# Rework of the final RMS norm: per-half squares on the scalar engine during the gate loop, with the row factor moved to the vector engine

A Trainium2 kernel in raw Bass, reviewed for correctness before it was run.

## The reference

~~~python
import jax, jax.numpy as jnp
from jax import lax
import numpy as np
D_MODEL = 1024
BATCH = 1
SEQ = 512
DEPTH = 1
PLE_DIM = 256
D_MIX = D_MODEL
CONV_CH = D_MIX // 2
CONV_GROUPS = 8
CONV_WIDTH = 31
ATTN_WIDTH = D_MIX - CONV_CH
HEAD_DIM = 64
N_HEADS = ATTN_WIDTH // HEAD_DIM
ROT_DIM = HEAD_DIM // 4
ROPE_THETA = 500000.0
MOBA_BLOCK = 256
MOBA_TOPK = 3
Q_CHUNK = 16
N_GROUPS = 4
EXPERTS_PER_GROUP = 8
N_EXPERTS = N_GROUPS * EXPERTS_PER_GROUP
TOPK_IN_GROUP = 2
D_EXPERT = D_MODEL // 4
IN_COLS = 2 * CONV_CH + 3 * ATTN_WIDTH
EPS = 1e-6
kernel_name = 'hymba_conformer_moba_hmoe_block'
def rms_norm(x, g):
    xf = x.astype(jnp.float32)
    y = xf * lax.rsqrt(jnp.mean(xf * xf, axis=-1, keepdims=True) + EPS)
    return (y * g.astype(jnp.float32)).astype(x.dtype)
def layer_norm(x, g, b):
    xf = x.astype(jnp.float32)
    mu = jnp.mean(xf, axis=-1, keepdims=True)
    var = jnp.mean(jnp.square(xf - mu), axis=-1, keepdims=True)
    y = (xf - mu) * lax.rsqrt(var + EPS) * g.astype(jnp.float32) + b.astype(jnp.float32)
    return y.astype(x.dtype)
def rope_tables(seq):
    pos = jnp.arange(seq, dtype=jnp.float32)
    inv_freq = jnp.power(jnp.float32(ROPE_THETA), -jnp.arange(0, ROT_DIM, 2, dtype=jnp.float32) / ROT_DIM)
    ang = pos[:, None] * inv_freq[None, :]
    return jnp.cos(ang), jnp.sin(ang)
def partial_rope(t, cos, sin):
    half = ROT_DIM // 2
    tf = t.astype(jnp.float32)
    t1 = tf[..., :half]
    t2 = tf[..., half:ROT_DIM]
    out = jnp.concatenate([t1 * cos - t2 * sin, t2 * cos + t1 * sin, tf[..., ROT_DIM:]], axis=-1)
    return out.astype(t.dtype)
def conformer_conv(a, gate, w_dw, b_dw, ln_g, ln_b):
    u = a * jax.nn.sigmoid(gate)
    kern = w_dw[:, None, :].astype(u.dtype)
    y = lax.conv_general_dilated(u, kern, window_strides=(1,), padding=[(CONV_WIDTH - 1, 0)],
                                 dimension_numbers=('NWC', 'WIO', 'NWC'),
                                 feature_group_count=CONV_CH)
    y = y + b_dw.astype(y.dtype)
    y = layer_norm(y, ln_g, ln_b)
    return jax.nn.silu(y)
def moba_attention(q, k, v):
    B, H, S, dh = q.shape
    nb = -(-S // MOBA_BLOCK)
    s_pad = nb * MOBA_BLOCK
    pad = s_pad - S
    padw = ((0, 0), (0, 0), (0, pad), (0, 0))
    qp, kp, vp = jnp.pad(q, padw), jnp.pad(k, padw), jnp.pad(v, padw)
    kb = kp.reshape(B, H, nb, MOBA_BLOCK, dh)
    vb = vp.reshape(B, H, nb, MOBA_BLOCK, dh)
    neg = jnp.finfo(jnp.float32).min
    k_mean = jnp.mean(kb.astype(jnp.float32), axis=3)
    q_blk = jnp.arange(s_pad) // MOBA_BLOCK
    gate = jnp.einsum('bhsd,bhnd->bhsn', qp.astype(jnp.float32), k_mean)
    past = jnp.arange(nb)[None, :] < q_blk[:, None]
    gate = jnp.where(past, gate, neg)
    n_sel = min(MOBA_TOPK, nb)
    _, sel = lax.top_k(gate, n_sel)
    sel_valid = sel < q_blk[:, None]
    n_chunks = s_pad // Q_CHUNK
    q_c = jnp.moveaxis(qp.reshape(B, H, n_chunks, Q_CHUNK, dh), 2, 0)
    sel_c = jnp.moveaxis(sel.reshape(B, H, n_chunks, Q_CHUNK, n_sel), 2, 0)
    val_c = jnp.moveaxis(sel_valid.reshape(B, H, n_chunks, Q_CHUNK, n_sel), 2, 0)
    scale = HEAD_DIM ** -0.5
    gather_blocks = jax.vmap(jax.vmap(lambda blocks, idx: blocks[idx]))
    q_off = jnp.arange(Q_CHUNK)
    k_off = jnp.arange(MOBA_BLOCK)
    def attend_chunk(args):
        c, qc, selc, validc = args
        start = c * Q_CHUNK
        blk = start // MOBA_BLOCK
        in_blk = start % MOBA_BLOCK + q_off
        k_sel = gather_blocks(kb, selc).astype(jnp.float32)
        v_sel = gather_blocks(vb, selc).astype(jnp.float32)
        k_own = lax.dynamic_index_in_dim(kb, blk, axis=2, keepdims=False).astype(jnp.float32)
        v_own = lax.dynamic_index_in_dim(vb, blk, axis=2, keepdims=False).astype(jnp.float32)
        qf = qc.astype(jnp.float32) * scale
        s_sel = jnp.einsum('bhqd,bhqnkd->bhqnk', qf, k_sel)
        s_sel = jnp.where(validc[..., None], s_sel, neg).reshape(B, H, Q_CHUNK, n_sel * MOBA_BLOCK)
        s_own = jnp.einsum('bhqd,bhkd->bhqk', qf, k_own)
        s_own = jnp.where(k_off[None, :] <= in_blk[:, None], s_own, neg)
        probs = jax.nn.softmax(jnp.concatenate([s_sel, s_own], axis=-1), axis=-1)
        p_sel = probs[..., :n_sel * MOBA_BLOCK].reshape(B, H, Q_CHUNK, n_sel, MOBA_BLOCK)
        p_own = probs[..., n_sel * MOBA_BLOCK:]
        out = (jnp.einsum('bhqnk,bhqnkd->bhqd', p_sel, v_sel)
               + jnp.einsum('bhqk,bhkd->bhqd', p_own, v_own))
        return out.astype(qc.dtype)
    out = lax.map(attend_chunk, (jnp.arange(n_chunks), q_c, sel_c, val_c))
    out = jnp.moveaxis(out, 0, 2).reshape(B, H, s_pad, dh)
    return out[:, :, :S]
def hier_moe(h, w_group, b_group, w_erouter, b_erouter, w_gate, w_up, w_down):
    hf = h.astype(jnp.float32)
    g_logits = hf @ w_group.astype(jnp.float32) + b_group.astype(jnp.float32)
    g_probs = jax.nn.softmax(g_logits, axis=-1)
    g_idx = jnp.argmax(g_logits, axis=-1)
    g_w = jnp.take_along_axis(g_probs, g_idx[..., None], axis=-1)
    e_all = jnp.einsum('bsd,gde->bsge', hf, w_erouter.astype(jnp.float32)) + b_erouter.astype(jnp.float32)
    e_logits = jnp.take_along_axis(e_all, g_idx[..., None, None], axis=2)[:, :, 0]
    top_vals, top_idx = lax.top_k(e_logits, TOPK_IN_GROUP)
    top_w = jax.nn.softmax(top_vals, axis=-1) * g_w
    expert_id = g_idx[..., None] * EXPERTS_PER_GROUP + top_idx
    gates = jnp.sum(jax.nn.one_hot(expert_id, N_EXPERTS, dtype=jnp.float32) * top_w[..., None], axis=-2)
    y = jnp.zeros(h.shape, jnp.float32)
    for e in range(N_EXPERTS):
        hid = jax.nn.silu(h @ w_gate[e]) * (h @ w_up[e])
        y = y + gates[..., e:e + 1] * (hid @ w_down[e]).astype(jnp.float32)
    return y.astype(h.dtype)
def setup_inputs(seed: int = 0) -> dict:
    key = jax.random.key(seed)
    ks = jax.random.split(key, 24)
    f32 = jnp.float32
    nrm = lambda k, shape, s: jax.random.normal(k, shape, f32) * s
    L = DEPTH
    return {
        'x': nrm(ks[0], (BATCH, SEQ, D_MODEL), 1.0),
        'p': nrm(ks[1], (DEPTH, BATCH, SEQ, PLE_DIM), 1.0),
        'g_mix': 1.0 + nrm(ks[2], (L, D_MODEL), 0.02),
        'w_in': nrm(ks[3], (L, D_MODEL, IN_COLS), D_MODEL ** -0.5),
        'w_dw': nrm(ks[4], (L, CONV_WIDTH, CONV_CH), CONV_WIDTH ** -0.5),
        'b_dw': nrm(ks[5], (L, CONV_CH), 0.02),
        'conv_ln_g': 1.0 + nrm(ks[6], (L, CONV_CH), 0.02),
        'conv_ln_b': nrm(ks[7], (L, CONV_CH), 0.02),
        'beta_conv': 1.0 + nrm(ks[8], (L, CONV_CH), 0.02),
        'beta_attn': 1.0 + nrm(ks[9], (L, ATTN_WIDTH), 0.02),
        'w_out': nrm(ks[10], (L, D_MIX, D_MODEL), D_MIX ** -0.5),
        'g_ffn': 1.0 + nrm(ks[11], (L, D_MODEL), 0.02),
        'w_group': nrm(ks[12], (L, D_MODEL, N_GROUPS), D_MODEL ** -0.5),
        'b_group': nrm(ks[13], (L, N_GROUPS), 0.01),
        'w_erouter': nrm(ks[14], (L, N_GROUPS, D_MODEL, EXPERTS_PER_GROUP), D_MODEL ** -0.5),
        'b_erouter': nrm(ks[15], (L, N_GROUPS, EXPERTS_PER_GROUP), 0.01),
        'w_gate': nrm(ks[16], (L, N_EXPERTS, D_MODEL, D_EXPERT), D_MODEL ** -0.5),
        'w_up': nrm(ks[17], (L, N_EXPERTS, D_MODEL, D_EXPERT), D_MODEL ** -0.5),
        'w_down': nrm(ks[18], (L, N_EXPERTS, D_EXPERT, D_MODEL), D_EXPERT ** -0.5),
        'g_ple': 1.0 + nrm(ks[19], (L, D_MODEL), 0.02),
        'w_ple_gate': nrm(ks[20], (L, D_MODEL, D_MODEL), D_MODEL ** -0.5),
        'b_ple_gate': nrm(ks[21], (L, D_MODEL), 0.02),
        'w_ple_proj': nrm(ks[22], (L, PLE_DIM, D_MODEL), PLE_DIM ** -0.5),
        'g_final': 1.0 + nrm(ks[23], (D_MODEL,), 0.02),
    }
def reference(x, p, g_mix, w_in, w_dw, b_dw, conv_ln_g, conv_ln_b, beta_conv, beta_attn, w_out,
              g_ffn, w_group, b_group, w_erouter, b_erouter, w_gate, w_up, w_down,
              g_ple, w_ple_gate, b_ple_gate, w_ple_proj, g_final):
    B, S, _ = x.shape
    cos, sin = rope_tables(S)
    splits = [CONV_CH, 2 * CONV_CH, 2 * CONV_CH + ATTN_WIDTH, 2 * CONV_CH + 2 * ATTN_WIDTH]
    to_heads = lambda t: t.reshape(B, S, N_HEADS, HEAD_DIM).transpose(0, 2, 1, 3)
    for i in range(DEPTH):
        h = rms_norm(x, g_mix[i])
        proj = h @ w_in[i]
        c_val, c_gate, q, k, v = jnp.split(proj, splits, axis=-1)
        conv_out = conformer_conv(c_val, c_gate, w_dw[i], b_dw[i], conv_ln_g[i], conv_ln_b[i])
        q = partial_rope(to_heads(q), cos, sin)
        k = partial_rope(to_heads(k), cos, sin)
        attn = moba_attention(q, k, to_heads(v))
        attn = attn.transpose(0, 2, 1, 3).reshape(B, S, ATTN_WIDTH)
        mixed = jnp.concatenate([rms_norm(conv_out, beta_conv[i]), rms_norm(attn, beta_attn[i])], axis=-1)
        x = x + mixed @ w_out[i]
        x = x + hier_moe(rms_norm(x, g_ffn[i]), w_group[i], b_group[i], w_erouter[i], b_erouter[i],
                         w_gate[i], w_up[i], w_down[i])
        gate = jax.nn.sigmoid(rms_norm(x, g_ple[i]) @ w_ple_gate[i] + b_ple_gate[i])
        x = x + (p[i] @ w_ple_proj[i]) * gate
    return rms_norm(x, g_final)
_drawn_inputs = setup_inputs
def setup_inputs(seed=0):
    import zlib
    import numpy as np
    out = dict(_drawn_inputs(seed))
    spreads = {}
    factors = {'conv_ln_g': 10.525,
     'conv_ln_b': 11.102,
     'beta_conv': 11.3,
     'beta_attn': 10.546,
     'b_group': 31.334,
     'b_erouter': 34.079,
     'g_ple': 64.0,
     'b_ple_gate': 64.0,
     'g_final': 8.495,
     'g_ffn': 4.983}
    for name, (base, spread) in spreads.items():
        noise = np.random.default_rng([zlib.crc32(name.encode()), seed]).standard_normal(out[name].shape)
        drawn = base * np.exp(spread * noise) if base else spread * noise
        out[name] = __import__('jax').numpy.asarray(drawn.astype(out[name].dtype))
    for name, factor in factors.items():
        out[name] = (out[name] * factor).astype(out[name].dtype)
    return out
~~~

## The kernel before

This version passed the check below.

Parts that the change does not touch are left out, as marked.

~~~python
from contextlib import ExitStack
import concourse.bass as bass
import concourse.mybir as mybir
import numpy as np
F32 = mybir.dt.float32
F32R = mybir.dt.float32r
I32 = mybir.dt.int32
ALU = mybir.AluOpType
ACT = mybir.ActivationFunctionType
AX = mybir.AxisListType
P = 128
D = 1024
S = 512
TT = S // P
DK = D // P
CH = 512
CM = CH // P
NH = 8
DH = 64
TAPS = 31
GLU2, GLU3, TURN, EARLY = 20, 34, 57, 71
TAPS_BY = (78, 85, 92, 99) + tuple(range(100, 112))
EPS = 1e-6
NG, NE, EG = 4, 32, 8
NR = NG + NE
F = 256
FK = F // P
CAP = 64
PAIRS = NE // 2
MOST = PAIRS + 2 * S // CAP
HALVES = MOST // 2
LISTS = MOST + 2
STEPS = S // CAP - 1
PD = 256
PK = PD // P
NOWHERE = 4 * S
ROOTS = 3 * TT + 2
FAR = 3.0e38
ROT, THETA = 16, 500000.0
C_ID, C_UP, C_ROT, C_IOTA = 0, P, 2 * P, 3 * P
C_MASK = 4 * P
C_COS = C_MASK + S
C_SIN = C_COS + S
C_RANK = C_SIN + S
C_SIDE = C_RANK + NE
C_GRP = C_SIDE + NE
C_TOK = C_GRP + NG
C_ROW = C_TOK + 2 * TT
C_THR = C_ROW + 2 * TT
C_TWO = C_THR + STEPS
C_EPS = C_TWO + HALVES
C_END = C_EPS + 1
PM = TAPS + 4
Q_BETA = CM * PM
Q_MIX, Q_FFN, Q_PLE = Q_BETA + CM, Q_BETA + CM + DK, Q_BETA + CM + 2 * DK
Q_RB = Q_BETA + CM + 3 * DK
Q_END = Q_RB + 1
def constants():
# ... lines 59 to 78 left out
    c[:, C_TOK:C_TOK + 2 * TT] = NOWHERE - np.tile(tok, (1, 2))
    c[:, C_ROW:C_ROW + 2 * TT] = NOWHERE - np.concatenate([tok, tok + S], axis=1)
    c[:, C_THR:C_THR + STEPS] = CAP * np.arange(1, STEPS + 1)
    c[:, C_TWO:C_TWO + HALVES] = 2 * np.arange(HALVES)
    c[:, C_EPS] = EPS
    return c
class Banks:
# ... lines 86 to 141 left out
            banks.use(("x2", t, kh), 2 * (t % 2) + kh)
    for q in range(2 * TT):
        banks.use(("pgate", q), 4 + q % 4)
def build(nc, x, w_in, w_out, w_r, w_gate, w_up, w_down, w_pg, w_pp, pT, b_pg, g_final, prm, cst, out):
    ctx = ExitStack()
    with ctx:
        def sb(name, shape, dt=F32):
            return ctx.enter_context(nc.sbuf_tensor(name, shape, dt))
        def over(name, start, lo, k, n):
            return nc.alloc_sbuf_tensor_at(name, [P, k, n], F32R, offset=start + 4 * lo)
        def sem(name):
            return ctx.enter_context(nc.semaphore(name))
        rows_d = nc.dram_tensor("rows_d", [S, D], F32).ap()
        y_d = nc.dram_tensor("y_d", [2 * S, D], F32).ap()
        bias_d = nc.dram_tensor("bias_d", [NR, 1], F32).ap()
        xs_start = nc.sbuf_base + 31
        xs_start -= xs_start % 32
        xs = sb("xs", [P, TT, D])
        mix_start = nc.sbuf_base + 32 - 1
        mix_start -= mix_start % 32
        mix = sb("mix", [P, 2 * CM * S])
        wring = sb("wring", [P, 2, 2, 3 * 2048])
        wring_start = nc.sbuf_base - 4 * 24576
        arena = sb("arena", [P, 14592])
        arena_start = nc.sbuf_base - 4 * 14592
        c = sb("c", [P, C_END])
        ones = sb("ones", [P, P])
        pr = sb("pr", [P, Q_END])
        wr = sb("wr", [P, DK, NR])
        lnr = sb("lnr", [P, S])
        mean_w = sb("mean_w", [P, P])
        sq = sb("sq", [P, 4, TT])
        ss = sb("ss", [P, 4, TT])
        rs = sb("rs", [P, 4, TT])
        gss = sb("gss", [P, 2, TT])
        grs = sb("grs", [P, 2, TT])
        nmax = sb("nmax", [P, 2, 2])
        psum_p = sb("psum_p", [P, 2, 2])
        pinv = sb("pinv", [P, 2, 2])
        lg = sb("lg", [P, TT, NR])
        rt = sb("rt", [P, 8, TT, NE])
        hot = sb("hot", [P, 2, TT, NE])
        sm = sb("sm", [P, 8, TT])
        by8 = sb("by8", [P, 7, 2 * TT])
        gw = sb("gw", [P, 2, TT])
        beyond = sb("beyond", [P, NE])
        scan = sb("scan", [P, 3, PAIRS // 2 + PAIRS])
        ofpair = sb("ofpair", [P, 2, MOST])
        fewer = sb("fewer", [P, HALVES + 1])
        halves = sb("halves", [1, 2], I32)
        first = sb("first", [1, PAIRS], I32)
        pass_of = sb("pass_of", [1, 2, MOST], I32)
        tlist = sb("tlist", [P, 2, LISTS], I32)
        tcur = sb("tcur", [P, 2], I32)
        ycur = sb("ycur", [P, 2], I32)
        def ar(lo, n):
            return arena[:, lo:lo + n]
        ident = c[:, C_ID:C_ID + P]
        bias_row = lnr[:, 0:NR]
        mixc = mix[:, 0:CM * S].rearrange("p (m t) -> p m t", m=CM)
        mixa = mix[:, CM * S:2 * CM * S].rearrange("p (m t) -> p m t", m=CM)
        plep = mix[:, :].rearrange("p (t n) -> p t n", t=TT)
        hT = ar(0, DK * S).rearrange("p (k t) -> p k t", k=DK)
        probT = ar(6144, 2 * 2 * S).rearrange("p (b h k) -> p b h k", b=2, h=2)
        xg = ar(0, 2 * D).rearrange("p (b n) -> p b n", b=2)
        xgT = ar(2048, 2 * D).rearrange("p (b k t) -> p b k t", b=2, k=DK)
        qT = ar(4096, CM * S).rearrange("p (m t) -> p m t", m=CM)
        xn = ar(4096, TT * D).rearrange("p (t k n) -> p t k n", t=TT, k=DK)
        xn_rows = ar(4096, TT * D).rearrange("p (t n) -> p t n", t=TT)
        yb = ar(4096, 2 * D).rearrange("p (b n) -> p b n", b=2)
        sil = ar(6144, 2 * F).rearrange("p (b n) -> p b n", b=2)
        hid = ar(6656, 2 * F).rearrange("p (b k n) -> p b k n", b=2, k=FK)
        hidT = ar(7168, 2 * F).rearrange("p (b k t) -> p b k t", b=2, k=FK)
        kT = ar(8192, CM * S).rearrange("p (m t) -> p m t", m=CM)
        wpp = ar(8192, PK * D).rearrange("p (k n) -> p k n", k=PK)
        vr = ar(10240, TT * CH).rearrange("p (t n) -> p t n", t=TT)
        pTs = ar(10240, PK * S).rearrange("p (k t) -> p k t", k=PK)
        onehot = ar(11264, 2 * TT * P).rearrange("p (j n) -> p j n", j=2 * TT)
        U = S + TAPS - 1
        u = ar(12288, CM * U).rearrange("p (m t) -> p m t", m=CM)
        sqa = qT
        sqc = ar(12288, CM * S).rearrange("p (m t) -> p m t", m=CM)
        free = 12288 + D
        cmp8 = ar(free, 2 * TT * LISTS).rearrange("p (j g) -> p j g", j=2 * TT)
        passhot = ar(free + 2 * TT * LISTS, 2 * TT * LISTS).rearrange("p (j g) -> p j g", j=2 * TT)
        numhot = ar(free + 4 * TT * LISTS, 4 * TT * LISTS).rearrange("p (j a g) -> p j a g", j=2 * TT, a=2)
        ended = ar(12288, MOST * PAIRS).rearrange("p (n g) -> p n g", n=MOST)
        sg = mixa
        rows16 = [mixa[:, 2 * g, :] for g in range(2)]
        rows_sin = [mixa[:, 2 * g + 1, :] for g in range(2)]
        junk0 = mix[:, 0:D]
        junk = ar(12288, D)
        flat = [wring[:, s].rearrange("p a n -> p (a n)") for s in range(2)]
        win = [flat[i // 3][:, (i % 3) * 4096:(i % 3 + 1) * 4096].rearrange("p (k n) -> p k n", k=DK)
# ... lines 236 to 251 left out
        yg = flat[1][:, 0:8 * D].rearrange("p (j n) -> p j n", j=8)
        gfin = flat[1][:, 8 * D:9 * D]
        brow = flat[1][:, 9 * D:10 * D]
        sgate = flat[1][:, 10 * D:12 * D].rearrange("p (b n) -> p b n", b=4)
# ... lines 256 to 262 left out
        pb = [ctx.enter_context(nc.psum_tensor(f"bank{i}", [P, 512], F32)) for i in range(8)]
# ... lines 264 to 282 left out
        bias_loaded = sem("bias_loaded")
        last_loaded = sem("last_loaded")
        pads_set = sem("pads_set")
        root_ready = sem("root_ready")
# ... lines 287 to 298 left out
        z_ready = sem("z_ready")
        silu_ready = sem("silu_ready")
        osq_ready = sem("osq_ready")
        wo_hi_ready = [sem(f"wo_hi_ready{w}") for w in range(2)]
        wo_lo_ready = [sem(f"wo_lo_ready{w}") for w in range(2)]
        mix_hi_ready = [sem(f"mix_hi_ready{w}") for w in range(2)]
        mix_lo_ready = [sem(f"mix_lo_ready{w}") for w in range(2)]
        exp_ready = sem("exp_ready")
        pinv_ready = sem("pinv_ready")
        prob_ready = sem("prob_ready")
        sqa_ready = sem("sqa_ready")
        attended = sem("attended")
        rs_ready = sem("rs_ready")
        rows_stored = sem("rows_stored")
        rstep = sem("rstep")
        exp_in = sem("exp_in")
        exp_out = sem("exp_out")
        chosen = sem("chosen")
        list_in = sem("list_in")
        list_ready = sem("list_ready")
        list_full = sem("list_full")
        plan_ready = sem("plan_ready")
        up_loaded = [sem(f"up_loaded{s}") for s in range(2)]
        dn_loaded = [sem(f"dn_loaded{s}") for s in range(2)]
        up_ready, dn_ready = sem("up_ready"), sem("dn_ready")
        sp_go = sem("sp_go")
        pool_go = sem("pool_go")
        tcur_ready = sem("tcur_ready")
        ycur_ready = sem("ycur_ready")
        gathered = [sem(f"gathered{s}") for s in range(2)]
        xgT_full = sem("xgT_full")
        xgT_ready = sem("xgT_ready")
        up_done = sem("up_done")
        sil_ready = sem("sil_ready")
        hid_ready = sem("hid_ready")
        hidT_full = sem("hidT_full")
        hidT_ready = sem("hidT_ready")
        down_done = sem("down_done")
        ya_ready, yd_ready = sem("ya_ready"), sem("yd_ready")
        y_stored = [sem(f"y_stored{s}") for s in range(2)]
        yg_loaded = [sem(f"yg_loaded{j}") for j in range(2 * TT)]
        x2_ready = sem("x2_ready")
        whi_ready, wlo_ready = sem("whi_ready"), sem("wlo_ready")
        xhi_ready = sem("xhi_ready")
        gated = sem("gated")
        x3_ready = sem("x3_ready")
        o_ready = sem("o_ready")
        out_stored = sem("out_stored")
        def wait(eng, s, v):
            if not isinstance(v, int) or v > 0:
                eng.wait_ge(s, v)
        def number(eng, ap, least, most):
            return eng.value_load(ap, min_val=least, max_val=most)
        def all_passes(eng, one):
            for s in range(2):
                one(s, s, 0)
            eng.wait_ge(plan_ready, 1)
            half = number(eng, halves[0:1, 0:1], PAIRS // 2, HALVES)
            with eng.Fori(1, half) as i:
                for s in range(2):
                    one(2 * i + s, s, i)
            return half
        block = ctx.enter_context(nc.Block())
        @block.sync
        def _(sp):
            for t in range(TT):
                sp.dma_start(xs[:, t, :], x[t * P:(t + 1) * P, :]).then_inc(x_loaded[t], 16)
            w_in_k = w_in.rearrange("(p k) n -> p k n", k=DK)
            for i in (0, 1, 2, 4):
                sp.dma_start(win[i], w_in_k[:, :, i * 512:(i + 1) * 512]).then_inc(win_loaded[i], 16)
            banks.wait_full(sp, ("val", CM - 1))
            sp.dma_start(win[3], w_in_k[:, :, 3 * 512:4 * 512]).then_inc(win_loaded[3], 16)
            def take_rows(g):
                if g == 0:
                    banks.wait_emptied(sp, ("val", CM - 1))
                for j in range(4):
                    banks.wait_emptied(sp, ("raw", 4 * g + j))
                    for hh in range(2):
                        sp.dma_start(rows16[g][32 * j + ROT * hh:32 * j + ROT * (hh + 1), :],
                                     raw_to(4 * g + j)[hh * DH:hh * DH + ROT, :]).then_inc(rows_taken[g], 16)
            def put_rows(g):
                sp.wait_ge(turned, 2 * g + 2)
                for j in range(4):
                    for hh in range(2):
                        sp.dma_start(raw_to(4 * g + j)[hh * DH:hh * DH + ROT, :],
                                     rows16[g][32 * j + ROT * hh:32 * j + ROT * (hh + 1), :]).then_inc(rows_back[g], 16)
            take_rows(0)
            put_rows(0)
            sp.wait_ge(prm_loaded, 32)
            sp.dma_start(bias_d, pr[0:NR, Q_RB:Q_RB + 1]).then_inc(rbias_stored, 16)
            banks.wait_full(sp, ("v", TT - 1))
# ... lines 390 to 393 left out
            banks.wait_full(sp, ("raw", 7))
            sp.dma_start(xs[:], x.rearrange("(t p) n -> p t n", p=P)).then_inc(x_again, 16)
            put_rows(1)
            def load_up(s, g, a):
# ... lines 398 to 462 left out
            sp.dma_start(brow, b_pg.rearrange("a n -> (a n)").partition_broadcast(P)).then_inc(bias_loaded, 16)
            sp.dma_start(gfin, g_final.partition_broadcast(P)).then_inc(last_loaded, 16)
            for q in range(2 * TT):
                t, cols = q // 2, slice(q % 2 * 512, (q % 2 + 1) * 512)
                sp.wait_ge(o_ready, q + 1)
                sp.dma_start(out[t * P:(t + 1) * P, cols], xn_rows[:, t, cols]).then_inc(out_stored, 16)
            sp.wait_ge(out_stored, 16 * 2 * TT)
        @block.gpsimd
        def _(pool):
            for m in range(CM):
                cols = slice(m * P, (m + 1) * P)
                for j in range(2):
                    pool.wait_ge(win_hi_ready[j], m + 1)
                    pool.tensor_tensor(win_lo[j][:, :, cols], win[j][:, :, cols], win_hi[j][:, :, cols].bitcast(F32),
                                       ALU.subtract).then_inc(win_lo_ready[j], 1)
            def split_mix(w, whole, m):
# ... lines 479 to 491 left out
            for t in range(TT):
                pool.wait_ge(xn_ready, TT + t + 1)
                pool.dma_start(rows_d[t * P:(t + 1) * P, :], xn_rows[:, t, :]).then_inc(rows_stored, 16)
            pool.wait_ge(rows_stored, 16 * TT)
            def gather(n, s, h):
# ... lines 497 to 532 left out
        def _(act):
# ... lines 534 to 537 left out
            eps = c[:, C_EPS:C_EPS + 1]
            def mean_root(which, t, unused):
                act.activation(unused, xs[:, t, :], ACT.Square, accum_out=sq[:, which, t:t + 1]).then_inc(root_ready, 1)
                act.wait_ge(root_ready, 2 * (which * TT + t) + 1)
                act.activation(ss[:, which, t:t + 1], sq[:, which, t:t + 1], ACT.Sqrt, scale=1.0 / D, bias=eps).then_inc(root_ready, 1)
            act.wait_ge(const_loaded, 32)
            for t in range(TT):
                act.wait_ge(x_loaded[t], 16)
                mean_root(0, t, junk0)
            act.wait_ge(prm_loaded, 32)
            def split_in(i, m):
                if m == 0:
                    act.wait_ge(win_loaded[i], 16)
                cols = slice(m * P, (m + 1) * P)
                act.activation(win_hi[i][:, :, cols], win[i][:, :, cols], ACT.Copy).then_inc(win_hi_ready[i], 1)
            split_in(0, 0)
            for k in range(DK):
                banks.wait_full(act, ("x", k))
                act.activation(hT_hi[:, k, :], bk(("x", k))[:], ACT.Copy,
                               scale=pr[:, Q_MIX + k:Q_MIX + k + 1]).then_inc(hT_hi_ready, 1)
            for m in range(CM):
                for i in range(2):
# ... lines 560 to 569 left out
            def split_out(w, m):
                gain = (m * PM + TAPS + 3, Q_BETA + m)[w]
                act.activation(wo_hi[w][:, m, :], (woc, woa)[w][:, m, :], ACT.Copy,
                               scale=pr[:, gain:gain + 1]).then_inc(wo_hi_ready[w], 1)
            for r in range(CM):
                if r % 2 == 0:
# ... lines 576 to 581 left out
            def exps(u_):
                i, b = u_ % TT, u_ % 2
                n = P * (i + 1)
                for hh in range(2):
                    banks.wait_emptied(act, ("score", u_, hh))
                    act.activation(prob[:, u_ % 4, hh, 0:n], prob[:, u_ % 4, hh, 0:n], ACT.Exp, scale=-1.0,
                                   bias=nmax[:, b, hh:hh + 1], accum_out=psum_p[:, b, hh:hh + 1]).then_inc(exp_ready, 1)
            def probs_out(u_):
                n = P * (u_ % TT + 1)
# ... lines 591 to 599 left out
            def attn_out(m):
                banks.wait_full(act, ("attn", m))
                attn = bk(("attn", m))
                act.activation(mix_hi[1][:, m, :], attn[:], ACT.Copy).then_inc(mix_hi_ready[1], 1)
                act.activation(sqa[:, m, :], attn[:], ACT.Square).then_inc(sqa_ready, 1)
                emptied(act.activation(mixa[:, m, :], attn[:], ACT.Copy), ("attn", m))
            units = CM * TT
# ... lines 607 to 623 left out
            banks.wait_full(act, "attn_sq")
            emptied(act.activation(gss[:, 1, :], bk("attn_sq")[:, 0:TT], ACT.Sqrt, scale=1.0 / CH, bias=eps), "attn_sq")
            for m in range(CM):
                if m < CM - 1:
                    act.wait_ge(centred, m + 1)
                else:
                    banks.wait_emptied(act, "mean")
                act.activation(sqc[:, m, :], mixc[:, m, :], ACT.Square).then_inc(csq_ready, 1)
            banks.wait_full(act, "var")
            emptied(act.activation(lnr[:], bk("var")[:], ACT.Sqrt, bias=eps), "var")
            for m in range(CM):
                act.wait_ge(z_ready, m + 1)
                base = m * PM + TAPS
                act.activation(mixc[:, m, :], mixc[:, m, :], ACT.Silu, scale=pr[:, base + 1:base + 2],
                               bias=pr[:, base + 2:base + 3]).then_inc(silu_ready, 1)
            for m in range(CM):
                act.wait_ge(silu_ready, m + 1)
                act.activation(mix_hi[0][:, m, :], mixc[:, m, :], ACT.Copy).then_inc(mix_hi_ready[0], 1)
                act.activation(sqc[:, m, :], mixc[:, m, :], ACT.Square).then_inc(osq_ready, 1)
            banks.wait_full(act, "conv_sq")
            emptied(act.activation(gss[:, 0, :], bk("conv_sq")[:, 0:TT], ACT.Sqrt, scale=1.0 / CH, bias=eps), "conv_sq")
            for t in range(TT):
                banks.wait_emptied(act, ("outc", 2 * t + 1))
                mean_root(1, t, junk)
                banks.wait_full(act, ("h2", t, 1))
                emptied(act.activation(hT[:, 4:8, t * P:(t + 1) * P], bk(("h2", t, 1))[:].rearrange("p (k n) -> p k n", k=4),
                                       ACT.Copy), ("h2", t, 1))
            def ple_out(q):
                banks.wait_full(act, ("ple", q))
                if q == 0:
                    banks.wait_full(act, ("outc", 2 * TT - 1))
                emptied(act.activation(plep[:, q // 2, (q % 2) * 512:(q % 2 + 1) * 512], bk(("ple", q))[:], ACT.Copy),
                        ("ple", q))
            act.wait_ge(exp_in, 1)
            act.activation(rt[:, 0, :, 0:NG], rt[:, 0, :, 0:NG], ACT.Exp).then_inc(exp_out, 1)
            act.wait_ge(exp_in, 2)
            act.activation(sm[:, 6, :], sm[:, 6, :], ACT.Exp).then_inc(exp_out, 1)
            for q in range(2 * TT):
                ple_out(q)
            def one(n, s, h):
                act.wait_ge(up_done, n + 1)
                wait(act, hid_ready, n - 1)
                act.activation(sil[:, s, :], pb[2 + s][:, 0:F], ACT.Silu).then_inc(sil_ready, 1)
                act.wait_ge(hidT_full, n + 1)
                wait(act, down_done, n - 1)
                act.activation(hidT[:, s], pb[4 + s][:, 0:F].rearrange("p (k t) -> p k t", k=FK), ACT.Copy).then_inc(hidT_ready, 1)
                act.wait_ge(down_done, n + 1)
                wait(act, y_stored[s], 16 * h)
                act.activation(yb[:, s, 0:512], pb[6][:], ACT.Copy).then_inc(ya_ready, 1)
            half = all_passes(act, one)
            def split_gate(h):
                act.wait_ge(pg_loaded[h], 16)
                for k in range(DK):
                    act.activation(wpg_hi[h][:, k, :], wpg[h][:, k, :], ACT.Copy,
                                   scale=pr[:, Q_PLE + k:Q_PLE + k + 1]).then_inc(whi_ready, 1)
            split_gate(0)
            act.wait_ge(gathered[0], 16 * half + 16)
            for t in range(TT):
                for kh in range(2):
                    banks.wait_full(act, ("x2", t, kh))
                    act.activation(x2_hi[:, 4 * kh:4 * kh + 4, t * P:(t + 1) * P],
                                   bk(("x2", t, kh))[:].rearrange("p (k n) -> p k n", k=4), ACT.Copy).then_inc(xhi_ready, 1)
                mean_root(2, t, junk)
            split_gate(1)
            for q in range(2 * TT):
                banks.wait_emptied(act, ("pgate", q))
                act.activation(sgate[:, q % 4, :], sgate[:, q % 4, :], ACT.Sigmoid).then_inc(gated, 1)
                if q >= TT:
                    act.wait_ge(x3_ready, 2 * (q + 1))
                    mean_root(3, q - TT, junk)
        @block.vector
        def _(dve):
            dve.memset(ones[:], 1.0).then_inc(pads_set, 1)
            dve.memset(mean_w[:], 1.0 / CH).then_inc(pads_set, 1)
            dve.memset(u[:, :, 0:TAPS - 1], 0.0).then_inc(pads_set, 1)
            dve.memset(scan[:], 0.0).then_inc(pads_set, 1)
            rsn = [0]
            def recip(out_ap, in_ap):
                dve.reciprocal(out_ap, in_ap).then_inc(rs_ready, 1)
                rsn[0] += 1
                dve.wait_ge(rs_ready, rsn[0])
            def permuted(ap):
                return ap.rearrange("p (n k) -> p k n", k=DK)
            def inverse(which, t):
                dve.wait_ge(root_ready, 2 * (which * TT + t) + 2)
                recip(rs[:, which, t:t + 1], ss[:, which, t:t + 1])
            def normal_rows(which, t):
                inverse(which, t)
                scaled_rows(which, t)
            def scaled_rows(which, t):
                dve.tensor_scalar(xn[:, t], permuted(xs[:, t, :]), rs[:, which, t:t + 1], None, ALU.mult).then_inc(xn_ready, 1)
            for t in range(TT):
                normal_rows(0, t)
            dve.wait_ge(prm_loaded, 32)
            for t in range(TT):
                dve.wait_ge(xn_ready, t + 1)
            for k in range(DK):
                dve.wait_ge(hT_hi_ready, k + 1)
                emptied(dve.scalar_tensor_tensor(out=hT_lo[:, k, :], in0=bk(("x", k))[:], scalar=pr[:, Q_MIX + k:Q_MIX + k + 1],
                                                 in1=hT_hi[:, k, :].bitcast(F32), op0=ALU.mult, op1=ALU.subtract), ("x", k))
            def glu(m):
                banks.wait_full(dve, ("val", m))
                banks.wait_emptied(dve, ("gate", m))
                if m == 0:
                    dve.wait_ge(pads_set, 4)
                emptied(dve.tensor_tensor(u[:, m, TAPS - 1:U], bk(("val", m))[:], sg[:, m, :], ALU.mult), ("val", m))
            def taps(lo, hi):
                for n in range(lo, hi):
                    j, mm = n % (2 * TAPS) // 2, 2 * (n // (2 * TAPS)) + n % 2
                    w = pr[:, mm * PM + j:mm * PM + j + 1]
                    if j == 0:
                        banks.wait_emptied(dve, ("val", mm))
                        ins = dve.tensor_scalar(mixc[:, mm, :], u[:, mm, 0:S], w, pr[:, mm * PM + TAPS:mm * PM + TAPS + 1],
                                                ALU.mult, ALU.add)
                    else:
# ... lines 739 to 749 left out
            def split_in(i, m):
                cols = slice(m * P, (m + 1) * P)
                dve.wait_ge(win_hi_ready[i], m + 1)
                dve.tensor_tensor(win_lo[i][:, :, cols], win[i][:, :, cols], win_hi[i][:, :, cols].bitcast(F32),
                                  ALU.subtract).then_inc(win_lo_ready[i], 1)
            glu(0)
# ... lines 756 to 781 left out
            def scores(u_):
                i, b = u_ % TT, u_ % 2
                n = P * (i + 1)
                for hh in range(2):
# ... lines 786 to 788 left out
                    ins = nc.vector.tensor_tensor_reduce(out=prob[:, u_ % 4, hh, 0:n], in0=bk(("score", u_, hh))[:, 0:n],
                                                         in1=c[:, C_MASK + S - n:C_MASK + S], scale=-1.0 / 8, scalar=FAR,
                                                         op0=ALU.add, op1=ALU.min, accum_out=nmax[:, b, hh:hh + 1])
                    emptied(ins, ("score", u_, hh))
            def normalise(u_):
# ... lines 794 to 801 left out
            def add_scaled(name, w, q):
                t, half = q // 2, q % 2
                cols = xs[:, t, half * 512:(half + 1) * 512]
                banks.wait_full(dve, name)
                emptied(dve.scalar_tensor_tensor(out=cols, in0=bk(name)[:], scalar=grs[:, w, t:t + 1], in1=cols,
                                                 op0=ALU.mult, op1=ALU.add), name)
            units = CM * TT
# ... lines 809 to 851 left out
            def logits_out(t):
                banks.wait_full(dve, "logit")
                return dve.scalar_tensor_tensor(out=lg[:, t, :], in0=bk("logit")[:, t * NR:(t + 1) * NR], scalar=rs[:, 1, t:t + 1],
                                                in1=bias_row, op0=ALU.mult, op1=ALU.add)
            for q in range(2 * TT):
# ... lines 857 to 862 left out
            columns_out(TT - 1)
            inverse(1, TT - 1)
            n = [0]
            def step(ins):
# ... lines 867 to 970 left out
            step(dve.tensor_tensor(gw[:, 1, :], gw[:, 0, :], sm[:, 6, :], ALU.mult))
            def x_out(n_, s):
                dve.wait_ge(xgT_full, n_ + 1)
                wait(dve, up_done, n_ - 1)
                for kh in range(2):
                    dve.tensor_tensor(
                        xgT[:, s, 4 * kh:4 * kh + 4, :], pb[kh][:].rearrange("p (k n) -> p k n", k=4),
                        pr[:, Q_FFN + 4 * kh:Q_FFN + 4 * kh + 4].rearrange("p (k n) -> p k n", n=1).broadcast_to([P, 4, P]),
                        ALU.mult).then_inc(xgT_ready, 1)
            def one(n_, s, h):
                dve.wait_ge(sil_ready, n_ + 1)
                wait(dve, hidT_full, n_ - 1)
                dve.tensor_tensor(hid[:, s], sil[:, s, :].rearrange("p (n k) -> p k n", k=FK),
                                  pb[2 + s][:, F:2 * F].rearrange("p (n k) -> p k n", k=FK), ALU.mult).then_inc(hid_ready, 1)
                x_out(n_ + 1, 1 - s)
                dve.wait_ge(down_done, n_ + 1)
                wait(dve, y_stored[s], 16 * h)
                dve.tensor_copy(yb[:, s, 512:D], pb[7][:]).then_inc(yd_ready, 1)
            x_out(0, 0)
            half = all_passes(dve, one)
            def split_gate(h):
                for k in range(DK):
                    dve.wait_ge(whi_ready, h * DK + k + 1)
                    dve.scalar_tensor_tensor(out=wpg_lo[h][:, k, :], in0=wpg[h][:, k, :], scalar=pr[:, Q_PLE + k:Q_PLE + k + 1],
                                             in1=wpg_hi[h][:, k, :].bitcast(F32), op0=ALU.mult,
                                             op1=ALU.subtract).then_inc(wlo_ready, 1)
            split_gate(0)
            for t in range(TT + 1):
                if t < TT:
                    for k in range(2):
                        dve.wait_ge(yg_loaded[2 * t + k], 16)
                        dve.scalar_tensor_tensor(out=xs[:, t, :], in0=yg[:, 2 * t + k, :], scalar=gw[:, k, t:t + 1],
                                                 in1=xs[:, t, :], op0=ALU.mult, op1=ALU.add).then_inc(x2_ready, 1)
                        dve.wait_ge(x2_ready, 2 * t + k + 1)
                if t >= 1:
                    for kh in range(2):
                        name = ("x2", t - 1, kh)
                        dve.wait_ge(xhi_ready, 2 * (t - 1) + kh + 1)
                        emptied(dve.tensor_tensor(
                            x2_lo[t - 1][:, 4 * kh:4 * kh + 4, :], bk(name)[:].rearrange("p (k n) -> p k n", k=4),
                            x2_hi[:, 4 * kh:4 * kh + 4, (t - 1) * P:t * P].bitcast(F32), ALU.subtract), name)
            for t in range(TT):
                inverse(2, t)
            assert rsn[0] == ROOTS
            split_gate(1)
            x3 = 0
            for q in range(2 * TT):
                half, t = q // TT, q % TT
                name = ("pgate", q)
                cols = slice(half * 512, (half + 1) * 512)
                banks.wait_full(dve, name)
                if q == 0:
                    dve.wait_ge(bias_loaded, 16)
                if q >= 4:
                    dve.wait_ge(x3_ready, 2 * (q - 3))
                emptied(dve.scalar_tensor_tensor(out=sgate[:, q % 4, :], in0=bk(name)[:], scalar=rs[:, 2, t:t + 1],
                                                 in1=brow[:, cols], op0=ALU.mult, op1=ALU.add), name)
                dve.wait_ge(gated, q + 1)
                dve.tensor_tensor(sgate[:, q % 4, :], sgate[:, q % 4, :], plep[:, t, cols], ALU.mult).then_inc(x3_ready, 1)
                x3 += 1
                dve.wait_ge(x3_ready, x3)
                dve.tensor_tensor(xs[:, t, cols], xs[:, t, cols], sgate[:, q % 4, :], ALU.add).then_inc(x3_ready, 1)
                x3 += 1
                if half == 1:
                    if t == 0:
                        dve.wait_ge(last_loaded, 16)
                    inverse(3, t)
                    for cols in (slice(0, 512), slice(512, D)):
                        dve.scalar_tensor_tensor(out=xn_rows[:, t, cols], in0=xs[:, t, cols], scalar=rs[:, 3, t:t + 1],
                                                 in1=gfin[:, cols], op0=ALU.mult, op1=ALU.mult).then_inc(o_ready, 1)
        @block.tensor
        def _(pe):
            pe.wait_ge(const_loaded, 32)
            for t in range(TT):
                pe.wait_ge(xn_ready, t + 1)
                for k in range(DK):
                    ins = pe.transpose(bk(("x", k))[:, t * P:(t + 1) * P], xn[:, t, k, :], ident)
                    if t == TT - 1:
                        filled(ins, ("x", k))
            def project(name, chunk, m):
                banks.wait_free(pe, name)
                pe.wait_ge(win_hi_ready[chunk], m + 1)
                parts = ((win_hi[chunk], hT_hi), (win_hi[chunk], hT_lo), (win_lo[chunk], hT_hi))
                for j, (w, h) in enumerate(parts):
                    if j == 2:
                        pe.wait_ge(win_lo_ready[chunk], m + 1)
                    for k in range(DK):
                        if name == ("val", 0) and j == 0:
                            pe.wait_ge(hT_hi_ready, k + 1)
                        if name == ("val", 0) and j == 1:
                            banks.wait_emptied(pe, ("x", k))
                        ins = pe.matmul(bk(name)[:], w[:, k, m * P:(m + 1) * P], h[:, k, :],
                                        start=(j == 0 and k == 0), stop=(j == 2 and k == DK - 1))
                filled(ins, name)
            for m in range(CM):
                for i, name in enumerate(("val", "gate")):
                    project((name, m), i, m)
            def project_raw(r):
                project(("raw", r), 2 if r % 4 < 2 else 3, 2 * (r // 4) + r % 2)
            def rotate(g):
                banks.wait_free(pe, ("rot", g))
                pe.wait_ge(rows_taken[g], 16 * 8)
                filled(pe.matmul(bk(("rot", g))[:], c[:, C_ROT:C_ROT + P], rows16[g], start=True, stop=True), ("rot", g))
            def values(t):
                banks.wait_free(pe, ("v", t))
                parts = ((hT_hi, win_hi[4]), (hT_lo, win_hi[4]), (hT_hi, win_lo[4]))
                for j, (h, w) in enumerate(parts):
                    if t == 0 and j != 1:
                        pe.wait_ge((win_hi_ready, None, win_lo_ready)[j][4], CM)
                    for k in range(DK):
                        ins = pe.matmul(bk(("v", t))[:], h[:, k, t * P:(t + 1) * P], w[:, k, :],
                                        start=(j == 0 and k == 0), stop=(j == 2 and k == DK - 1))
                filled(ins, ("v", t))
            for r in range(CM):
                project_raw(r)
# ... lines 1086 to 1099 left out
            def score(u_):
# ... lines 1101 to 1104 left out
                for hh in range(2):
                    name = ("score", u_, hh)
                    banks.wait_free(pe, name)
                    rows = slice(hh * DH, (hh + 1) * DH)
                    filled(pe.matmul(bk(name)[:, 0:n], qT[rows, m, i * P:(i + 1) * P], kT[rows, m, 0:n],
                                     start=True, stop=True), name)
# ... lines 1111 to 1165 left out
            def turn_rows(t):
                for half in range(2):
                    banks.wait_emptied(pe, ("outc", 2 * t + half))
                rows = xs[:, t, :].rearrange("p (n k) -> p k n", k=DK)
                for kh in range(2):
                    name = ("h2", t, kh)
# ... lines 1172 to 1308 left out
            def turn_x2(t):
                pe.wait_ge(x2_ready, 2 * (t + 1))
                for kh in range(2):
                    name = ("x2", t, kh)
                    banks.wait_free(pe, name)
                    for k in range(4):
                        cols = slice((4 * kh + k) * P, (4 * kh + k + 1) * P)
                        ins = pe.transpose(bk(name)[:, k * P:(k + 1) * P], xs[:, t, cols], ident)
                    filled(ins, name)
            turn_x2(0)
# ... lines 1319 to 1327 left out
def kernel(x, p, g_mix, w_in, w_dw, b_dw, conv_ln_g, conv_ln_b, beta_conv, beta_attn, w_out, g_ffn, w_group, b_group,
# ... lines 1329 to 1346 left out
    args = [nc.dram_tensor(name, v.shape, mybir.dt.from_np(v.dtype), kind="ExternalInput").ap() for name, v in arrays.items()]
    out = nc.dram_tensor("out_rows", (S, D), F32, kind="ExternalOutput").ap()
# ... lines 1349 to 1352 left out
~~~

## The change

The closing RMS norm used to begin only when a row tile's second half was finished, and it went through a Square, a Sqrt and a reciprocal across two engines. This version squares each 512-column half on the scalar engine as soon as that half of `xs` is final, one trip behind the sigmoid. The `1.0 / 32` scale makes the two accumulated sums add up to the mean square. The vector engine then adds the halves and `EPS`, forms the per-row factor itself, and scales the rows one trip late in `final_out`, so that neither engine stalls on the other and no Sqrt alternates with the Sigmoid.

~~~diff
--- before.py
+++ after.py
@@ -183,8 +183,11 @@
         hot = sb("hot", [P, 2, TT, NE])
         sm = sb("sm", [P, 8, TT])
         by8 = sb("by8", [P, 7, 2 * TT])
         gw = sb("gw", [P, 2, TT])
+        sqh = sb("sqh", [P, 2, TT])
+        ssf = sb("ssf", [P, TT])
+        rsf = sb("rsf", [P, TT])
         beyond = sb("beyond", [P, NE])
         scan = sb("scan", [P, 3, PAIRS // 2 + PAIRS])
         ofpair = sb("ofpair", [P, 2, MOST])
         fewer = sb("fewer", [P, HALVES + 1])
@@ -340,8 +343,10 @@
         x2_ready = sem("x2_ready")
         whi_ready, wlo_ready = sem("whi_ready"), sem("wlo_ready")
         xhi_ready = sem("xhi_ready")
         gated = sem("gated")
+        squared = [sem(f"squared{h}") for h in range(2)]
+        final_root = sem("final_root")
         x3_ready = sem("x3_ready")
         o_ready = sem("o_ready")
         out_stored = sem("out_stored")
         def wait(eng, s, v):
@@ -684,14 +689,19 @@
                     act.activation(x2_hi[:, 4 * kh:4 * kh + 4, t * P:(t + 1) * P],
                                    bk(("x2", t, kh))[:].rearrange("p (k n) -> p k n", k=4), ACT.Copy).then_inc(xhi_ready, 1)
                 mean_root(2, t, junk)
             split_gate(1)
+            def square_out(q):
+                half, t = q // TT, q % TT
+                act.wait_ge(x3_ready, 2 * (q + 1))
+                act.activation(junk[:, 0:512], xs[:, t, half * 512:(half + 1) * 512], ACT.Square, scale=1.0 / 32,
+                               accum_out=sqh[:, half, t:t + 1]).then_inc(squared[half], 1)
             for q in range(2 * TT):
                 banks.wait_emptied(act, ("pgate", q))
                 act.activation(sgate[:, q % 4, :], sgate[:, q % 4, :], ACT.Sigmoid).then_inc(gated, 1)
-                if q >= TT:
-                    act.wait_ge(x3_ready, 2 * (q + 1))
-                    mean_root(3, q - TT, junk)
+                if q >= 1:
+                    square_out(q - 1)
+            square_out(2 * TT - 1)
         @block.vector
         def _(dve):
             dve.memset(ones[:], 1.0).then_inc(pads_set, 1)
             dve.memset(mean_w[:], 1.0 / CH).then_inc(pads_set, 1)
@@ -1012,8 +1022,21 @@
             for t in range(TT):
                 inverse(2, t)
             assert rsn[0] == ROOTS
             split_gate(1)
+            def final_out(t):
+                if t == 0:
+                    dve.wait_ge(last_loaded, 16)
+                for half in range(2):
+                    dve.wait_ge(squared[half], t + 1)
+                dve.scalar_tensor_tensor(out=ssf[:, t:t + 1], in0=sqh[:, 0, t:t + 1], scalar=EPS, in1=sqh[:, 1, t:t + 1],
+                                         op0=ALU.add, op1=ALU.add).then_inc(final_root, 1)
+                dve.wait_ge(final_root, 2 * t + 1)
+                dve.tensor_scalar(rsf[:, t:t + 1], ssf[:, t:t + 1], 0.0, -0.5, ALU.add, ALU.mult).then_inc(final_root, 1)
+                dve.wait_ge(final_root, 2 * t + 2)
+                for cols in (slice(0, 512), slice(512, D)):
+                    dve.scalar_tensor_tensor(out=xn_rows[:, t, cols], in0=xs[:, t, cols], scalar=rsf[:, t:t + 1],
+                                             in1=gfin[:, cols], op0=ALU.mult, op1=ALU.mult).then_inc(o_ready, 1)
             x3 = 0
             for q in range(2 * TT):
                 half, t = q // TT, q % TT
                 name = ("pgate", q)
@@ -1024,21 +1047,17 @@
                 if q >= 4:
                     dve.wait_ge(x3_ready, 2 * (q - 3))
                 emptied(dve.scalar_tensor_tensor(out=sgate[:, q % 4, :], in0=bk(name)[:], scalar=rs[:, 2, t:t + 1],
                                                  in1=brow[:, cols], op0=ALU.mult, op1=ALU.add), name)
+                if q > TT:
+                    final_out(t - 1)
                 dve.wait_ge(gated, q + 1)
                 dve.tensor_tensor(sgate[:, q % 4, :], sgate[:, q % 4, :], plep[:, t, cols], ALU.mult).then_inc(x3_ready, 1)
                 x3 += 1
                 dve.wait_ge(x3_ready, x3)
                 dve.tensor_tensor(xs[:, t, cols], xs[:, t, cols], sgate[:, q % 4, :], ALU.add).then_inc(x3_ready, 1)
                 x3 += 1
-                if half == 1:
-                    if t == 0:
-                        dve.wait_ge(last_loaded, 16)
-                    inverse(3, t)
-                    for cols in (slice(0, 512), slice(512, D)):
-                        dve.scalar_tensor_tensor(out=xn_rows[:, t, cols], in0=xs[:, t, cols], scalar=rs[:, 3, t:t + 1],
-                                                 in1=gfin[:, cols], op0=ALU.mult, op1=ALU.mult).then_inc(o_ready, 1)
+            final_out(TT - 1)
         @block.tensor
         def _(pe):
             pe.wait_ge(const_loaded, 32)
             for t in range(TT):
~~~

## The check

The check is the build for the chip, then a run in the instruction-level simulator with its race detector on. The run must end, and the outputs must be finite and agree with the reference within bounds. The ways it can end:

A. it passes
B. a data race: two accesses to the same memory (SBUF, PSUM or DRAM) that nothing orders, a PSUM bank conflict among them
C. a semaphore race: a wait that different increments can meet, or an increment or clear that is not ordered with a wait and can change what the wait sees
D. deadlock or hang: instructions wait on each other for ever, whether the build finds the cycle, the simulator stops, or the run times out
E. NaN or inf turns up in an output or on the way
F. wrong values: finite, but they differ from the reference by more than the check allows
G. a read of memory that was never written or still holds another tile's data, or an access out of bounds
H. the build refuses the kernel: no space, an operand or instruction that the hardware rules do not allow, or a check of the builder such as low-precision accumulation
I. the chip stops the program with an error

## The review, before the run

**Numerics of the row factor (least trusted).** `square_out` computes Square with `scale=1.0 / 32`, so each half accumulates sum(x²)/1024. `final_out` forms `ssf` = half 0 + `EPS` + half 1, which is exactly mean(x²) + EPS.

The next line has to produce the inverse square root. It is `dve.tensor_scalar(rsf[:, t:t + 1], ssf[:, t:t + 1], 0.0, -0.5, ALU.add, ALU.mult)`, which evaluates (ssf + 0.0) · (−0.5). The constant −0.5 fits as an exponent but is applied here as a factor.

With mean square 4 the reference factor is 0.5, while this code gives −2. With mean square 1 it gives −0.5 in place of 1. The ratio to the right factor is −0.5 · ms^1.5, so the sign is wrong for every row.

Nothing later repairs it. `rsf` goes straight into the `scalar_tensor_tensor` that writes `xn_rows`, and SP stores those rows to `out`. The old path, `Sqrt` in `mean_root(3, …)` followed by `inverse(3, t)`, is gone. The result is finite, so neither NaN nor inf is expected.

**`xs`: DVE add, then ACT square and DVE scaling.** `square_out(q)` waits `x3_ready` ≥ 2(q+1). DVE makes two increments per trip and the second belongs to the add, so the half is final. `final_out(t)` reads both halves after `squared[0]` and `squared[1]` ≥ t+1. The ACT squares behind those counts themselves waited for the adds, so the same-engine read after write is ordered. Safe.

**`sqh`, `ssf`, `rsf`.** `sqh` columns are distinct and are read after `squared`. The `ssf` read waits `final_root` ≥ 2t+1 and the `rsf` read waits ≥ 2t+2, with two increments per tile. Every column is written before it is read. Safe.

**Deadlock.** At q = 5, DVE first issues the op that empties `("pgate", 5)`, then enters `final_out(0)` and waits `squared[1]` ≥ 1. ACT at q = 5 needs only that emptying, runs the sigmoid, then `square_out(4)`, which needs `x3_ready` ≥ 10. DVE reached 10 at the end of trip 4.

Trips 6 and 7 repeat this with 12 and 14. The trailing `square_out(7)` needs 16, which DVE reaches before `final_out(3)`. The totals are four on each `squared[h]`, eight on `final_root` and eight on `o_ready`, which is what SP waits for. No cycle.

**`xn_rows` and `gfin`.** The rows are written later than before, so no new overlap with earlier users arises. `last_loaded` is still waited at t = 0, before the first read of `gfin`. Safe.

**`junk`.** `junk[:, 0:512]` is written again by successive ACT squares with no wait aimed at that overwrite. Both writes are on ACT, whose queue the Trainium skill's PSUM page calls strict FIFO, and nothing reads the buffer. The region is written earlier than the old `mean_root(3, …)` did. However, `mean_root(2, t, junk)` already overwrote all of it after the half-0 weights and the first x2 tiles were split. The half-1 weights cannot lie there either, since the old kernel wrote `junk` while they were still in use. A small race risk remains if the detector dislikes same-engine overwrites.

**`sgate`.** The slot rewrite at q ≥ 4 still follows `x3_ready` ≥ 2(q−3). Unchanged.

**Counts left behind.** `assert rsn[0] == ROOTS` still sees 3·4+2 = 14. The dropped `inverse(3, t)` calls came after it. Nothing visible waits on the removed `root_ready` increments.

**Space and operands.** The new tiles take 64 bytes per partition. Adding up the visible allocations gives about 211,000 bytes, against the 212,992 usable that the Trainium skill's SBUF page implies (224 KiB less the 16 KiB scratch). Three more semaphores are unlikely to exceed the 256 on the core, of which some are reserved. The immediate `EPS` in `scalar_tensor_tensor` is an ordinary fp32 constant scalar.

Chances: A 2%, B 4%, C 1%, D 1%, E 1%, F 88%, G 1%, H 2%, I 0%.

Forecast: F

## The result

The version failed with a data race.

~~~text
RaceCondition: Single-core race (core 0)
WRITE(arena) without proper synchronization with prior op WRITE(arena) which is Activation instruction #276, but this WRITE is only synchronized with Activation instructions through #275.
Prior Instruction I-1026 : ACT Activation wait:S[x3_ready]>=2 out=[dt.float32@arena_set+12288:[[14592, 128], [1, 512]], dt.float32@sqh_set:[[8, 128], [1, 1]]] in=[dt.float32@xs_set:[[4096, 128], [1, 512]], 0, 0.03125, 0] func=ActivationFunctionType.Square  update:S[squared0]++1
Current Instruction I-1030 : ACT Activation wait:S[x3_ready]>=4 out=[dt.float32@arena_set+12288:[[14592, 128], [1, 512]], dt.float32@sqh_set+1:[[8, 128], [1, 1]]] in=[dt.float32@xs_set+1024:[[4096, 128], [1, 512]], 0, 0.03125, 0] func=ActivationFunctionType.Square  update:S[squared0]++1
~~~

## The repair

A later version passed the same check. Against the failing version:

~~~diff
--- before.py
+++ after.py
@@ -179,20 +179,18 @@
         psum_p = sb("psum_p", [P, 2, 2])
         pinv = sb("pinv", [P, 2, 2])
         lg = sb("lg", [P, TT, NR])
         rt = sb("rt", [P, 8, TT, NE])
         hot = sb("hot", [P, 2, TT, NE])
         sm = sb("sm", [P, 8, TT])
         by8 = sb("by8", [P, 7, 2 * TT])
         gw = sb("gw", [P, 2, TT])
         sqh = sb("sqh", [P, 2, TT])
-        ssf = sb("ssf", [P, TT])
-        rsf = sb("rsf", [P, TT])
         beyond = sb("beyond", [P, NE])
         scan = sb("scan", [P, 3, PAIRS // 2 + PAIRS])
         ofpair = sb("ofpair", [P, 2, MOST])
         fewer = sb("fewer", [P, HALVES + 1])
         halves = sb("halves", [1, 2], I32)
         first = sb("first", [1, PAIRS], I32)
         pass_of = sb("pass_of", [1, 2, MOST], I32)
         tlist = sb("tlist", [P, 2, LISTS], I32)
         tcur = sb("tcur", [P, 2], I32)
@@ -338,19 +336,20 @@
         hidT_ready = sem("hidT_ready")
         down_done = sem("down_done")
         ya_ready, yd_ready = sem("ya_ready"), sem("yd_ready")
         y_stored = [sem(f"y_stored{s}") for s in range(2)]
         yg_loaded = [sem(f"yg_loaded{j}") for j in range(2 * TT)]
         x2_ready = sem("x2_ready")
         whi_ready, wlo_ready = sem("whi_ready"), sem("wlo_ready")
         xhi_ready = sem("xhi_ready")
         gated = sem("gated")
-        squared = [sem(f"squared{h}") for h in range(2)]
+        squared = sem("squared")
+        half_ready = sem("half_ready")
         final_root = sem("final_root")
         x3_ready = sem("x3_ready")
         o_ready = sem("o_ready")
         out_stored = sem("out_stored")
         def wait(eng, s, v):
             if not isinstance(v, int) or v > 0:
                 eng.wait_ge(s, v)
         def number(eng, ap, least, most):
             return eng.value_load(ap, min_val=least, max_val=most)
@@ -687,26 +686,32 @@
                 for kh in range(2):
                     banks.wait_full(act, ("x2", t, kh))
                     act.activation(x2_hi[:, 4 * kh:4 * kh + 4, t * P:(t + 1) * P],
                                    bk(("x2", t, kh))[:].rearrange("p (k n) -> p k n", k=4), ACT.Copy).then_inc(xhi_ready, 1)
                 mean_root(2, t, junk)
             split_gate(1)
             def square_out(q):
                 half, t = q // TT, q % TT
                 act.wait_ge(x3_ready, 2 * (q + 1))
+                wait(act, squared, q)
                 act.activation(junk[:, 0:512], xs[:, t, half * 512:(half + 1) * 512], ACT.Square, scale=1.0 / 32,
-                               accum_out=sqh[:, half, t:t + 1]).then_inc(squared[half], 1)
+                               accum_out=sqh[:, half, t:t + 1]).then_inc(squared, 1)
+            def final_root_of(t):
+                act.wait_ge(half_ready, 1)
+                act.wait_ge(squared, TT + t + 1)
+                act.activation(ss[:, 3, t:t + 1], sqh[:, 1, t:t + 1], ACT.Sqrt, bias=sq[:, 3, t:t + 1]).then_inc(final_root, 1)
             for q in range(2 * TT):
                 banks.wait_emptied(act, ("pgate", q))
                 act.activation(sgate[:, q % 4, :], sgate[:, q % 4, :], ACT.Sigmoid).then_inc(gated, 1)
-                if q >= 1:
-                    square_out(q - 1)
-            square_out(2 * TT - 1)
+                if q > TT:
+                    final_root_of(q - TT - 1)
+                square_out(q)
+            final_root_of(TT - 1)
         @block.vector
         def _(dve):
             dve.memset(ones[:], 1.0).then_inc(pads_set, 1)
             dve.memset(mean_w[:], 1.0 / CH).then_inc(pads_set, 1)
             dve.memset(u[:, :, 0:TAPS - 1], 0.0).then_inc(pads_set, 1)
             dve.memset(scan[:], 0.0).then_inc(pads_set, 1)
             rsn = [0]
             def recip(out_ap, in_ap):
                 dve.reciprocal(out_ap, in_ap).then_inc(rs_ready, 1)
@@ -1020,48 +1025,46 @@
                             x2_lo[t - 1][:, 4 * kh:4 * kh + 4, :], bk(name)[:].rearrange("p (k n) -> p k n", k=4),
                             x2_hi[:, 4 * kh:4 * kh + 4, (t - 1) * P:t * P].bitcast(F32), ALU.subtract), name)
             for t in range(TT):
                 inverse(2, t)
             assert rsn[0] == ROOTS
             split_gate(1)
             def final_out(t):
                 if t == 0:
                     dve.wait_ge(last_loaded, 16)
-                for half in range(2):
-                    dve.wait_ge(squared[half], t + 1)
-                dve.scalar_tensor_tensor(out=ssf[:, t:t + 1], in0=sqh[:, 0, t:t + 1], scalar=EPS, in1=sqh[:, 1, t:t + 1],
-                                         op0=ALU.add, op1=ALU.add).then_inc(final_root, 1)
-                dve.wait_ge(final_root, 2 * t + 1)
-                dve.tensor_scalar(rsf[:, t:t + 1], ssf[:, t:t + 1], 0.0, -0.5, ALU.add, ALU.mult).then_inc(final_root, 1)
-                dve.wait_ge(final_root, 2 * t + 2)
+                dve.wait_ge(final_root, t + 1)
+                recip(rs[:, 3, t:t + 1], ss[:, 3, t:t + 1])
                 for cols in (slice(0, 512), slice(512, D)):
-                    dve.scalar_tensor_tensor(out=xn_rows[:, t, cols], in0=xs[:, t, cols], scalar=rsf[:, t:t + 1],
+                    dve.scalar_tensor_tensor(out=xn_rows[:, t, cols], in0=xs[:, t, cols], scalar=rs[:, 3, t:t + 1],
                                              in1=gfin[:, cols], op0=ALU.mult, op1=ALU.mult).then_inc(o_ready, 1)
             x3 = 0
             for q in range(2 * TT):
                 half, t = q // TT, q % TT
                 name = ("pgate", q)
                 cols = slice(half * 512, (half + 1) * 512)
                 banks.wait_full(dve, name)
                 if q == 0:
                     dve.wait_ge(bias_loaded, 16)
                 if q >= 4:
                     dve.wait_ge(x3_ready, 2 * (q - 3))
                 emptied(dve.scalar_tensor_tensor(out=sgate[:, q % 4, :], in0=bk(name)[:], scalar=rs[:, 2, t:t + 1],
                                                  in1=brow[:, cols], op0=ALU.mult, op1=ALU.add), name)
-                if q > TT:
-                    final_out(t - 1)
                 dve.wait_ge(gated, q + 1)
                 dve.tensor_tensor(sgate[:, q % 4, :], sgate[:, q % 4, :], plep[:, t, cols], ALU.mult).then_inc(x3_ready, 1)
                 x3 += 1
                 dve.wait_ge(x3_ready, x3)
                 dve.tensor_tensor(xs[:, t, cols], xs[:, t, cols], sgate[:, q % 4, :], ALU.add).then_inc(x3_ready, 1)
                 x3 += 1
+                if q == TT:
+                    dve.wait_ge(squared, TT)
+                    dve.tensor_scalar(sq[:, 3, :], sqh[:, 0, :], EPS, None, ALU.add).then_inc(half_ready, 1)
+                if q > TT:
+                    final_out(t - 1)
             final_out(TT - 1)
         @block.tensor
         def _(pe):
             pe.wait_ge(const_loaded, 32)
             for t in range(TT):
                 pe.wait_ge(xn_ready, t + 1)
                 for k in range(DK):
                     ins = pe.transpose(bk(("x", k))[:, t * P:(t + 1) * P], xn[:, t, k, :], ident)
                     if t == TT - 1:
~~~

## Which parts matter

Each of these was run through the same check:

- only the part of the repair at lines 1029 to 1037 (from `for half in range(2):`) of the failing version: failed with a data race, as before
- the repair without its part at lines 188 to 189 (from `ssf = sb("ssf", [P, TT])`) of the failing version: passed the check
- the repair without its part at lines 701 to 703 (from `if q >= 1:`) of the failing version: deadlocked ("DeadlockException: Deadlock detected! / simulate(): machine quiescent with 9 timeline(s) still parked — deadlock: /   core 0 I-1048: parked on SemWait { wait: SyncWait { sync_type: semaphore, id: 114, ant_name: Some("bank_free6"), wait_mode: sem_ge_imm, wait_value: Some(12), wait_reg: None }, receive_overhead_ns: 8 }")
- the repair without its part at lines 1051 to 1059 (from `if q > TT:`) of the failing version: deadlocked ("DeadlockException: Deadlock detected! / simulate(): machine quiescent with 10 timeline(s) still parked — deadlock: /   core 0 I-1048: parked on SemWait { wait: SyncWait { sync_type: semaphore, id: 227, ant_name: Some("half_ready"), wait_mode: sem_ge_imm, wait_value: Some(1), wait_reg: None }, receive_overhead_ns: 4 }")

## Why

**The fault.** `square_out` writes the scratch `junk[:, 0:512]` on every call. Its only wait is `act.wait_ge(x3_ready, 2 * (q + 1))`, and for `square_out(1)` to `square_out(4)` nothing makes the square wait until the previous one has finished. The later ones are ordered by the `squared[1]` wait in `final_out`, which DVE passes before the add that they wait for.

**How the message arises.** The prior instruction waits `x3_ready`>=2 and writes `sqh` column 0, so it is `square_out(0)`. The current one waits `x3_ready`>=4, writes column 1 and reads `xs_set+1024`, so it is `square_out(1)`. Both write `arena_set+12288`.

In the failing loop ACT's order is: trip 1 sigmoid(1), `square_out(0)`; trip 2 sigmoid(2), `square_out(1)`. DVE brings `x3_ready` to 4 with the add of trip 1, after waiting `gated` ≥ 2, which sigmoid(1) supplies.

The wait in `square_out(1)` therefore proves ACT complete only through sigmoid(1), the activation directly before `square_out(0)`. That fits the report's "through #275" against prior operation #276: one instruction short. Calling each square a trip late, after the next sigmoid, creates this gap.

The removed path had no such gap. `mean_root` follows its Square with `act.wait_ge(root_ready, 2 * (which * TT + t) + 1)`, so the scratch write has finished before ACT goes on.

**What removes it.** `wait(act, squared, q)`, with one `squared` semaphore for both halves, makes each square wait for all earlier ones. That is a true ordering of the two writes, not a silenced check. Calling `square_out(q)` in trip q also puts sigmoid(q), on which DVE's add depends, after `square_out(q - 1)`. By the code that might close the gap alone, but it was not run.

The run without the part at lines 701 to 703 keeps the late calls together with the new wait, and it deadlocked instead of racing. In that variant no call to `final_root_of` remains. In code order DVE's `final_out(0)`, in trip 5, comes before the trip 6 operation that empties `("pgate", 6)`. `final_out(0)` waits for `final_root` for ever, and ACT in trip 6 waits for that emptying; the bank is 4 + 6 % 4 = 6, as in `bank_free6`. ACT had by then passed `square_out(1)`. This supports the wait as sufficient, if the detector checks as instructions execute.

Without lines 1051 to 1059 nothing increments `half_ready`. ACT waits for it in `final_root_of(0)`, while DVE waits in `final_out(0)` for the `final_root` that follows. Both deadlocks come from separating halves of the new Sqrt route, not from the race.

**Unrelated to the race.** The part at lines 1029 to 1037 alone still raced, so the factor's computation is not the cause. Dropping `ssf` and `rsf` is tidying: the repair passes without it.

**A second error.** `0.0, -0.5, ALU.add, ALU.mult` yields −0.5 · `ssf` instead of an inverse square root. The repair replaces it with Sqrt and `recip`. The run stopped at the race, and no run shows a value comparison with this line in place.

**A small race fix, not run.** In `square_out`, for q ≥ 1, add `act.wait_ge(squared[(q - 1) // TT], (q - 1) % TT + 1)`. By the arithmetic, wrong values would then follow unless the factor is repaired too.

## On a chip

The race itself should do no harm: both writes go to scratch that no printed line reads afterwards, so by those lines their order cannot reach the output; this rests on the printed code. The −0.5 factor would give finite rows of the wrong sign on a chip as well; this rests on the arithmetic and was not run.

## The review in hindsight

The review saw the right place and gave it little weight. Its step was: "with no wait aimed at that overwrite. Both writes are on ACT, whose queue the Trainium skill's PSUM page calls strict FIFO, and nothing reads the buffer." It leaned on queue order counting as ordering for the detector and on an unread buffer being exempt. It did add that a small race risk remained "if the detector dislikes same-engine overwrites", but it left B at 4%.

The printed code argued against the first. `mean_root` waits on its own engine's Square before going on, so every printed earlier write of `junk` was followed by such a wait, and for the final squares the change had deleted it. Other ACT code also waits on ACT's own counts, for example `act.wait_ge(silu_ready, m + 1)`.

Tracing `square_out(1)` back through `x3_ready` ≥ 4 and `gated` ≥ 2 ends at sigmoid(1), one instruction before the first square. The review did this kind of count for deadlock and for `xs`, but not for `junk`.

Its arithmetic on −0.5 holds by the printed code. But the forecast needed the first failure, and the run ended with the race report at the second square; no comparison of the outputs is shown.

## What to carry to other kernels

When a helper that waits for its own result is replaced by one that does not, check what that wait ordered besides the result, scratch outputs included. In this kernel with manual semaphores the detector reported two writes by one engine to the same scratch that no semaphore wait ordered, though no printed line reads it afterwards, so queue order is not enough for it. For each reuse, follow the wait back to the exact last instruction it proves complete: in a software-pipelined loop it can fall one short. When two faults are found, ask which one the run meets first.
